# A change to a kernel

A Trainium2 kernel in Tile. Each change is traced through the code before it is run; then its result is given, and at the end why.

## The inputs

From the reference program:

~~~python
D_MODEL = 1024
BATCH = 1
SEQ = 256
DEPTH = 2
N_META = 16
CHUNK = 64
PAD_FRONT = (-N_META) % CHUNK
BRANCH_WIDTH = 512
N_BRANCH = 4
D_FF = 4 * D_MODEL
NORM_EPS = 1e-6
RET_HEADS = 4
RET_DK = 64
RET_DV = 128
RET_ROPE_BASE = 10000.0
S5_GROUP = 16
S5_GROUPS = BRANCH_WIDTH // S5_GROUP
S5_STATE = 64
SSD_HEADDIM = 64
SSD_HEADS = BRANCH_WIDTH // SSD_HEADDIM
SSD_GROUPS = 2
SSD_STATE = 128
SSD_CONV = 4
SSD_CONV_DIM = BRANCH_WIDTH + 2 * SSD_GROUPS * SSD_STATE
HG_HEADS = 4
HG_DK = BRANCH_WIDTH // HG_HEADS
HG_DV = BRANCH_WIDTH // HG_HEADS
IN_SIZES = (RET_HEADS * RET_DK, RET_HEADS * RET_DK, RET_HEADS * RET_DV, RET_HEADS * RET_DV,
            BRANCH_WIDTH,
            BRANCH_WIDTH, SSD_CONV_DIM, SSD_HEADS,
            HG_HEADS * HG_DK, HG_HEADS * HG_DK, HG_HEADS * HG_DV, HG_HEADS * HG_DV,
            N_BRANCH * D_MODEL)
IN_DIM = sum(IN_SIZES)
kernel_name = 'hybrid_ret_s5_ssd_hgrn2_trunk'
_first_inputs = setup_inputs
~~~

The reference program's inputs, by name, type and shape:

~~~text
x: float32 [1, 256, 1024]
meta_tokens: float32 [16, 1024]
w_in: float32 [2, 1024, 9736]
w_branch: float32 [2, 4, 512, 1024]
w_out: float32 [2, 1024, 1024]
norm_pre_mix: float32 [2, 1024]
norm_post_mix: float32 [2, 1024]
norm_pre_mlp: float32 [2, 1024]
norm_post_mlp: float32 [2, 1024]
w_up: float32 [2, 1024, 4096]
w_down: float32 [2, 4096, 1024]
ret_gn_w: float32 [2, 512]
s5_lam_re: float32 [2, 32, 64]
s5_lam_im: float32 [2, 32, 64]
s5_b_re: float32 [2, 32, 64, 16]
s5_b_im: float32 [2, 32, 64, 16]
s5_c_re: float32 [2, 32, 16, 64]
s5_c_im: float32 [2, 32, 16, 64]
s5_d: float32 [2, 512]
s5_log_step: float32 [2, 32]
s5_glu_w: float32 [2, 512, 1024]
s5_glu_b: float32 [2, 1024]
ssd_conv_w: float32 [2, 4, 1024]
ssd_conv_b: float32 [2, 1024]
ssd_dt_bias: float32 [2, 8]
ssd_a_log: float32 [2, 8]
ssd_d: float32 [2, 8]
ssd_norm_w: float32 [2, 512]
hgrn_lb: float32 [2, 512]
hgrn_norm_w: float32 [2, 512]
~~~

## The kernel

This version passes the check below. Parts that the changes do not touch are left out, as marked.

~~~python
from contextlib import ExitStack, nullcontext
import numpy as np
import concourse.bass as bass
import concourse.tile as tile
from concourse import mybir
from concourse._compat import with_exitstack
F32 = mybir.dt.float32
F32R = mybir.dt.float32r
I32 = mybir.dt.int32
AF = mybir.ActivationFunctionType
ALU = mybir.AluOpType
PSUM = bass.MemoryType.PSUM
D = 1024
DEPTH = 2
NMETA = 16
T = 272
NX = 256
EPS = 1e-6
CH = 64
O_RQ, O_RK, O_RV, O_RG = 0, 256, 512, 1024
O_S5, O_SZ, O_XBC, O_DT = 1536, 2048, 2560, 3584
O_HQ, O_HF, O_HI, O_HG = 3592, 4104, 4616, 5128
O_GATE = 5640
B_S5, B_HG, B_SSD, B_RET = 1, 3, 2, 0
def chunk_order():
    order = []
    for l in range(DEPTH):
        def win(off, n):
            return [("in", l, off + 128 * i) for i in range(n)]
        def gates(n):
            return win(O_GATE + n * D, 8)
        def branch(n):
            return [("br", l, n, m) for m in range(0, 8, 2)]
        order += win(O_HF, 4) + win(O_HQ, 4) + win(O_HI, 4) + win(O_XBC, 8) + win(O_S5, 4) + win(O_HG, 4)
        order += gates(B_HG) + win(O_SZ, 4) + branch(B_HG) + gates(B_SSD)
        order += win(O_RQ, 2) + win(O_RK, 2) + win(O_RV, 4) + branch(B_SSD) + win(O_RG, 4) + gates(B_RET)
        order += gates(B_S5) + [("glu", l, i) for i in range(4)] + branch(B_RET) + branch(B_S5)
        order += [("out", l, m) for m in range(8)]
        order += [("up", l, m) for m in range(32)]
        order += [("dn", l, m, c) for m in range(8) for c in range(4)]
    return order
ORDER = chunk_order()
GRP = 1
PARAMS = {}
# ... lines 45 to 50 left out
NPAR = _n
CONSTS = {}
# ... lines 53 to 57 left out
NCONST = _n
SSDC = {"inde": (0, 384), "indo": (384, 384), "rm": (768, 272), "rst": (1040, 272)}
NSSDC = 1312
NST, NHI, NLO = 3, 3, 2
PD, PS = 1500, 400
HN, FP = 3000, 3000
RES_DVE, RES_END = 6, 6
RES_PE = ("mb", "mb", "mc")
STORE = ((3, 5), (6, 8), (5, 6))
HOLD = 2
OK = 4
HL, EH = (2, 3), (3, 4)
AK, WARM = 5, 14
LH, LO, LU = (2,), (2,), (2,)
ENG = mybir.EngineType
LEVELS = (0, 1, 2, 4, 8, 16, 32)
def shape_constants():
    f = np.float32
    p = np.arange(128)
    c = np.zeros((128, NCONST), f)
    def put(name, a):
        o, w = CONSTS[name]
        c[:, o:o + w] = a
# ... lines 81 to 127 left out
def layout(inp):
# ... lines 129 to 157 left out
    def put(l, name, v):
        o, n = PARAMS[name]
        par[l, :, o:o + n] = v
    def cols(v):
        return v.reshape(-1, 128).T
    for l in range(DEPTH):
# ... lines 164 to 174 left out
        put(l, "s5d", np.tile(a["s5_d"][l].reshape(16, 32), (1, 4)).T)
# ... lines 176 to 191 left out
EXP_C = (1.9875691500e-4, 1.3981999507e-3, 8.3334519073e-3, 4.1665795894e-2, 1.6666665459e-1, 5.0000001201e-1)
MAGIC = 12582912.0
PIO2 = (1.5703125, 4.83751296997e-4, 7.54978995489e-8)
SIN_C = (-1.9515295891e-4, 8.3321608736e-3, -1.6666654611e-1)
COS_C = (2.443315711809948e-5, -1.388731625493765e-3, 4.166664568298827e-2)
GELU_A, GELU_B = 0.7978845608028654, 0.044715
class Net:
    def __init__(self, ctx, tc, io, dbg=None):
        self.tc, self.nc, self.io, self.dbg = tc, tc.nc, io, dbg or {}
        nc = self.nc
        pool = lambda n, b=1, **k: ctx.enter_context(tc.tile_pool(name=n, bufs=b, **k))
        self.cp = pool("cp")
        self.wp = pool("wp")
        self.xp = pool("xp")
        self.tp = pool("tp")
        self.sp = pool("sp")
        self.pg = pool("pg", 3, space=PSUM)
        self.pm = pool("pm", 2, space=PSUM)
        self.uid = 0
        self.h = self.cp.tile([128, 8, T], F32, name="h")
        self.cst = self.cp.tile([128, NCONST], F32, name="cst")
        self.par = self.cp.tile([128, DEPTH, NPAR], F32, name="par")
        self.lvl = self.cp.tile([128, len(LEVELS), 128], mybir.dt.uint8, name="lvl")
        hv = io["h"].rearrange("p (k t) -> p k t", k=8)
        with tc.high_priority(offset=30000):
            nc.sync.dma_start(out=self.par, in_=io["par"])
        with tc.high_priority(offset=10000):
            for k in range(0, 8, 2):
                nc.sync.dma_start(out=self.h[:, k:k + 2], in_=hv[:, k:k + 2])
        self.wi = 0
        self.wq = []
        self.hold = {}
    def slot(self, k, shape, dt=F32):
        self.uid += 1
        return self.tp.tile(shape, dt, tag=f"S{k}", bufs=1, name=f"S{k}_{self.uid}")
    def s5t(self, tag):
        self.uid += 1
        return self.xp.tile([128, 1088], F32, tag=tag, bufs=1, name=f"{tag}_{self.uid}")
    def load_after(self, out, in_, dep):
        self.nc.gpsimd.tensor_copy(out[(slice(None),) + (slice(0, 1),) * (len(out.shape) - 1)],
                                   dep[(slice(None),) + (slice(0, 1),) * (len(out.shape) - 1)])
        self.nc.scalar.dma_start(out=out, in_=in_)
    def t1(self, shape, dt=F32, tag="T1", bufs=6):
        self.uid += 1
        return self.sp.tile(shape, dt, tag=tag, bufs=bufs, name=f"{tag}_{self.uid}")
    def bank(self, tag="ma"):
        self.uid += 1
        return self.pm.tile([128, 512], F32, tag=tag, bufs={"ma": 2, "mb": 2, "mc": 1}[tag], name=f"{tag}_{self.uid}")
    def gbank(self):
        self.uid += 1
        return self.pg.tile([128, 512], F32, tag="g", name=f"g_{self.uid}")
    def c(self, name):
        o, w = CONSTS[name]
        return self.cst[:, o:o + w]
    def p(self, l, name, i=None):
        o, w = PARAMS[name]
        return self.par[:, l, o:o + w] if i is None else self.par[:, l, o + i:o + i + 1]
    def dump(self, name, ap):
        if name in self.dbg:
            self.nc.sync.dma_start(out=self.dbg[name], in_=ap)
    def behind(self, *key):
        return self.tc.issue_after(self.hold[key].ins) if key in self.hold else nullcontext()
    def chunk(self, *want):
        nc = self.nc
        assert ORDER[self.wi] == want, (ORDER[self.wi], want)
        if not self.wq:
            with self.tc.high_priority(offset=PD if self.wi else 20000):
                g = self.wi // GRP
                if g == 6:
                    lv = self.slot(7, [128, len(LEVELS), 128], I32)
                    nc.sync.dma_start(out=lv, in_=self.io["lvl"].rearrange("p (l s) -> p l s", l=len(LEVELS)))
                    nc.gpsimd.tensor_copy(self.lvl, lv)
                st = self.wp.tile([128, 1024], F32, tag="wst", bufs=NST, name=f"wst{g}")
                nc.sync.dma_start(out=st, in_=self.io["w"][g])
                self.wq = [st]
        st = self.wq.pop(0)
        with self.tc.high_priority(offset=PS):
            hi = self.wp.tile([128, 1024], F32R, tag="whi", bufs=NHI, name=f"whi{self.wi}")
            lo = self.wp.tile([128, 1024], F32R, tag="wlo", bufs=NLO, name=f"wlo{self.wi}")
            with self.behind(self.wi, 0):
                a = nc.scalar.activation(hi, st, AF.Copy)
            with self.behind(self.wi, 1):
                nc.vector.tensor_tensor(out=lo, in0=st, in1=hi.bitcast(F32), op=ALU.subtract)
            if self.wi == 0:
                self.begin = a
        self.wi += 1
        return hi, lo
    def gemm(self, out, w, wk, x, xk, n, start=True, stop=True, after=None, late=False):
        hi, lo = w
        at = x if callable(x) else lambda k: (x[0][:, k, x[2]], x[1][:, k, x[2]])
        for k in range(n):
            a = hi[:, (wk + k) * 128:(wk + k + 1) * 128]
            b = lo[:, (wk + k) * 128:(wk + k + 1) * 128]
            r, s = at(xk + k)
            st, en = start and k == 0, stop and k == n - 1
            with self.tc.issue_after(after[1].ins) if after and k == after[0] else nullcontext():
                self.nc.tensor.matmul(out, lhsT=a, rhs=r, start=st, stop=False)
            self.nc.tensor.matmul(out, lhsT=a, rhs=s, start=False, stop=False)
            if not late:
                end = self.nc.tensor.matmul(out, lhsT=b, rhs=r, start=False, stop=en)
        if late:
            for k in range(n):
                end = self.nc.tensor.matmul(out, lhsT=lo[:, (wk + k) * 128:(wk + k + 1) * 128], rhs=at(xk + k)[0],
                                            start=False, stop=stop and k == n - 1)
        return end
    def proj(self, l, off, x, n=T, late=False, after=None):
        ps = self.gbank()[:, :n]
        self.gemm(ps, self.chunk("in", l, off), 0, x, 0, 8, late=late, after=after)
        return ps
    def split(self, src, hi, lo, scale=1.0):
        nc = self.nc
        nc.scalar.activation(hi, src, AF.Copy, scale=scale)
        if scale == 1.0:
            nc.vector.tensor_tensor(out=lo, in0=src, in1=hi.bitcast(F32), op=ALU.subtract)
        else:
            nc.vector.scalar_tensor_tensor(out=lo, in0=src, scalar=scale, in1=hi.bitcast(F32), op0=ALU.mult,
                                           op1=ALU.subtract)
    def rsqrt(self, ps, n, r, eps=True, table=None):
        a = self.nc.scalar.activation(r, ps, AF.Ln, scale=1.0 / n, bias=self.eps if eps else 0.0)
        if table:
            with self.tc.issue_after(a.ins):
                self.tables(table)
        self.act = self.nc.scalar.activation(r, r, AF.Exp, scale=-0.5)
    def tables(self, name):
        self.tc.keep_in_program_order(self.nc.scalar.preload_act_table_set(name))
    def xhl(self, l, nm):
        return (self.xp.tile([128, 8, T], F32R, tag="xh", name=f"xh_{nm}{l}"),
                self.xp.tile([128, 8, T], F32R, tag="xl", name=f"xl_{nm}{l}"))
    def run(self):
        nc = self.nc
        self.eps = self.cp.tile([128, 1], F32, name="eps")
        nc.vector.memset(self.eps, EPS)
        nc.scalar.preload_act_table_set("natural_log")
        self.kpad = [self.cp.tile([128, 2, 384], F32, name=f"kpad{i}") for i in range(2)]
        self.onesr = self.cp.tile([128, 128], F32R, name="onesr")
        self.vpad = [self.cp.tile([128, 512], F32, name=f"vpad{i}") for i in range(2)]
# ... lines 328 to 332 left out
        for _ in range(WARM):
            nc.tensor.matmul(ps, lhsT=z, rhs=z, start=True, stop=True)
        for l in range(DEPTH):
            self.layer(l)
    def layer(self, l):
        nc = self.nc
        last = l == DEPTH - 1
        t0 = NMETA if last else 0
        N = T - t0
        full, sl = slice(0, T), slice(t0, T)
        h = self.h
        if l == 0:
            with self.tc.high_priority(offset=1440):
                nc.sync.dma_start(out=self.cst, in_=self.io["cst"])
            self.pre = self.pre_tiles(0, "npre", full, False)
            with self.tc.high_priority(offset=3000):
                for k in range(8):
                    for f in self.pre[2]:
                        f(k)
            self.hold.update({(2, 0): self.sq, (1, 1): self.add, (2, 1): self.add})
        nh, nl, _, ps = self.pre
        ps = ps()
        xh, xl = self.xhl(l, "u")
        r = self.t1([128, T], tag="rs", bufs=2)
        with self.tc.high_priority(offset=3000):
            self.rsqrt(ps, D, r, table="exp_and_others" if l == 0 else None)
            if l:
                self.tables("exp_and_others")
            if EH[l]:
                self.hold[self.wi + EH[l], 0] = self.act
        def norm():
            for k in range(8):
                u = self.t1([128, T], tag="sq", bufs=3)
                nc.vector.scalar_tensor_tensor(out=u, in0=h[:, k], scalar=self.p(l, "npre", k), in1=r, op0=ALU.mult,
                                               op1=ALU.mult)
                self.split(u, xh[:, k], xl[:, k])
        u_raw = lambda k: (nh(k), nl(k))
        u_all, u_sl = (xh, xl, full), (xh, xl, sl)
        hg = self.hgrn_in(l, u_raw, r, norm, t0)
        if l == 0:
            self.scalars()
        yhg = self.hgrn(l, hg)
        ysd = self.ssd(l, self.ssd_in(l, u_all))
        if l == 0:
            self.s5_params()
        s5y = self.s5(l, self.s5_in(l, u_all))
        g = self.gate_silu(l, O_HG, u_sl, N, 5)
        yhg = self.finish(l, "hg", yhg, self.hf(l, "hgn"), g, sl)
        G = self.gates(l, B_HG, u_sl, N, (3, 4))
        z = self.gate_silu(l, O_SZ, u_sl, N, 1)
        self.acc = self.xp.tile([128, 8, T], F32, tag="big", name=f"acc{l}")
        self.merge(l, B_HG, yhg, G, sl, True)
        ysd = self.ssd_fin(l, ysd, z, sl)
        if not last:
            idle, self.ahead = self.s5_prep(l + 1, 0)
        G = self.gates(l, B_SSD, u_sl, N, (10, 12))
        rt = self.ret_in(l, u_all, t0)
        self.merge(l, B_SSD, ysd, G, sl, False)
        yr = self.ret(l, rt)
        yr = self.finish(l, "ret", yr, self.hf(l, "gnw"), self.gate_silu(l, O_RG, u_sl, N, 5), sl)
        G = self.gates(l, B_RET, u_sl, N, (3, 4))
        G5 = self.gates(l, B_S5, u_sl, N, (10, 12))
        s5y = self.glu(l, s5y, (8, 2), sl)
        self.merge(l, B_RET, yr, G, sl, False)
        self.merge(l, B_S5, s5y, G5, sl, False)
        mh, ml = self.xhl(l, "m")
        for k in range(8):
            self.split(self.acc[:, k, sl], mh[:, k, sl], ml[:, k, sl], scale=0.5)
        first = []
        def project(m, ps):
            first.append(self.gemm(ps, self.chunk("out", l, m), 0, (mh, ml, sl), 0, 8,
                                   after=(OK, first[0]) if m == 1 else None, late=m in LO))
        mw, ps = self.sums_of(l, "npost", N, project)
        nh, nl, fs, ps2 = self.pre_tiles(l, "npm", sl, True)
        self.residual(mw, ps, sl, fs)
        if not last:
            self.fill(idle[0])
        ps = ps2()
        e4, e2 = (self.t1([128, T], tag=t, bufs=b)[:, :N] for t, b in (("e4", 1), ("tmp", 4)))
# ... lines 412 to 414 left out
        for m in range(32):
            ps = self.gbank()[:, :N]
            self.gemm(ps, self.chunk("up", l, m), 0, lambda k: (nh(k), nl(k)), 0, 8, late=m in LU)
            if m % 4 == 0:
                i = m // 2
                hid.append(tuple(self.slot(k, [128, 4, T], F32R) if k < 15 else
                                 self.xp.tile([128, 4, T], F32R, tag="yh", name=f"hid{l}") for k in (i, i + 1)))
# ... lines 422 to 424 left out
            nc.gpsimd.tensor_tensor(out=q, in0=a, in1=a, op=ALU.mult)
            self.split(q, hid[-1][0][:, m % 4, :N], hid[-1][1][:, m % 4, :N])
        def down(m, ps):
            for c in range(4):
                w = self.chunk("dn", l, m, c)
                for i in range(2):
                    a, b = hid[2 * c + i]
                    self.gemm(ps, w, 4 * i, (a, b, slice(0, N)), 0, 4, start=(c == 0 and i == 0),
                              stop=(c == 3 and i == 1))
        dw, ps = self.sums_of(l, "npom", N, down, e4)
        if last:
            fs = None
        else:
            self.pre = self.pre_tiles(l + 1, "npre", full, False)
            fs = self.pre[2]
        self.residual(dw, ps, sl, fs, eps=False)
        if not last:
            self.fill(idle[1])
    def pre_tiles(self, l, wname, sl, big):
        nc = self.nc
# ... lines 445 to 451 left out
        acc, last, seen = self.t1([128, T], tag="ssq", bufs=2)[:, :n], {}, []
        def hi(k):
            nc.scalar.activation(nh(k), self.h[:, k, sl], AF.Copy, scale=self.p(l, wname, k))
        def sq(k):
            last["q"] = q = self.t1([128, T], tag="sq", bufs=3)[:, :n] if seen else acc
            self.sq = nc.scalar.activation(q, self.h[:, k, sl], AF.Square)
            if 0 < len(seen) < 7:
                e = nc.gpsimd if l or big else nc.vector
                self.add = e.tensor_tensor(out=acc, in0=acc, in1=q, op=ALU.add)
            seen.append(k)
        def lo(k):
            nc.vector.scalar_tensor_tensor(out=nl(k), in0=self.h[:, k, sl], scalar=self.p(l, wname, k),
                                           in1=nh(k).bitcast(F32), op0=ALU.mult, op1=ALU.subtract)
        def sums():
            ps = self.bank("ma")[:, :n]
            with self.tc.high_priority(offset=3000):
                nc.tensor.matmul(ps, lhsT=self.c("ones"), rhs=acc, start=True, stop=False)
                self.ones = nc.tensor.matmul(ps, lhsT=self.c("ones"), rhs=last["q"], start=False, stop=True)
            return ps
        return nh, nl, (hi, sq, lo), sums
    def sums_of(self, l, wname, N, mm, extra=None):
        nc = self.nc
        big = self.xp.tile([128, 8, T], F32, tag="big", name=f"big_{wname}{l}")
# ... lines 475 to 494 left out
    def fill(self, f):
        with self.tc.high_priority(offset=FP):
            f(self.tc.issue_after(self.ones.ins), self.tc.issue_after(self.act.ins))
    def residual(self, mw, ps, sl, fs, eps=True):
        nc = self.nc
        r = self.t1([128, T], tag="rs", bufs=2)[:, :sl.stop - sl.start]
        out = self.io["out"].rearrange("p (k t) -> p k t", k=8)
        def mul(e, k):
            e.tensor_tensor(out=mw[:, k], in0=mw[:, k], in1=r, op=ALU.mult)
        def add(e, k):
            e.tensor_tensor(out=self.h[:, k, sl], in0=self.h[:, k, sl], in1=mw[:, k], op=ALU.add)
# ... lines 506 to 541 left out
    def store(self, out, mw, sl, m, n):
        d = self.nc.sync.dma_start(out=out[:, 0:m], in_=mw[:, 0:m])
        for a, b in STORE:
            with self.tc.issue_after(d.ins):
                d = self.nc.sync.dma_start(out=out[:, a:b], in_=self.h[:, a:b, sl])
    def gates(self, l, n, u, N, gs):
        G = [self.slot(k, [128, 4, T]) for k in gs]
        for m in range(8):
            ps = self.proj(l, O_GATE + n * D + m * 128, u, N)
            self.nc.scalar.activation(G[m // 4][:, m % 4, :N], ps, AF.Tanh, scale=0.5)
        return G
    def merge(self, l, n, y, G, sl, first):
        nc = self.nc
        N = sl.stop - sl.start
        for m in range(8):
            g = G[m // 4][:, m % 4, :N]
            if m % 2 == 0:
                w = self.chunk("br", l, n, m)
            ps = self.gbank()[:, :N]
            self.gemm(ps, w, 4 * (m % 2), (y[0], y[1], sl), 0, 4)
            a = self.acc[:, m, sl]
            if first:
                nc.vector.scalar_tensor_tensor(out=a, in0=g, scalar=1.0, in1=ps, op0=ALU.add, op1=ALU.mult)
            else:
                t = self.t1([128, T], tag="tmp", bufs=4)[:, :N]
                nc.vector.scalar_tensor_tensor(out=t, in0=g, scalar=1.0, in1=ps, op0=ALU.add, op1=ALU.mult)
                nc.gpsimd.tensor_tensor(out=a, in0=a, in1=t, op=ALU.add)
    def gate_silu(self, l, off, u, N, k):
        nc = self.nc
        g = self.slot(k, [128, 4, T])[:, :, :N]
        for i in range(4):
            ps = self.proj(l, off + 128 * i, u, N)
            nc.scalar.activation(g[:, i], ps, AF.Tanh, scale=0.5)
            nc.vector.scalar_tensor_tensor(out=g[:, i], in0=g[:, i], scalar=1.0, in1=ps, op0=ALU.add, op1=ALU.mult)
        return g
    def ypair(self, l, nm):
        return (self.xp.tile([128, 4, T], F32R, tag="yh", bufs=1, name=f"yh_{nm}{l}"),
                self.xp.tile([128, 4, T], F32R, tag="yl", bufs=1, name=f"yl_{nm}{l}"))
    def turn(self, out, x, rhs=None):
        if rhs is None:
            self.nc.tensor.transpose(out, x, self.c("ident"))
        else:
            self.nc.tensor.matmul(out, lhsT=x, rhs=rhs, start=True, stop=True)
    def tokens(self, fm, rhs, dst01, dst2, tag="ma"):
        nc = self.nc
        ps = self.bank(tag).rearrange("p (s e) -> p s e", s=4)
        for s in range(2):
            self.turn(ps[:, s], fm[:, 128 * s:128 * s + 128], rhs)
        self.turn(ps[0:16, 2], fm[:, 256:272], rhs)
        nc.scalar.activation(dst01, ps[:, 0:2], AF.Copy)
        nc.scalar.activation(dst2, ps[0:16, 2], AF.Copy)
    def scores(self, *many, rows=128):
        nc = self.nc
        for s, (c0, q0) in enumerate(((0, 0), (272, 128), (416, 256))):
            for ps, k, q, base in many:
                b = slice(base, base + rows)
                nc.tensor.matmul(ps[:, c0:c0 + T - q0], lhsT=k[b, 128 * s:128 * s + 128], rhs=q[b, q0:T], start=True,
                                 stop=True)
    def attend(self, *many):
        nc = self.nc
        for s, (t, p0) in enumerate(((0, 0), (128, 272), (256, 416))):
            for out, v01, v2, P in many:
                nc.tensor.matmul(out[:, t:T], lhsT=v01[s] if s < 2 else v2, rhs=P[:, p0:p0 + T - t], start=s == 0,
                                 stop=s == 2)
    def total(self, ps, x):
        hi, lo = (self.t1([128, T], F32R, tag=t, bufs=b) for t, b in (("tmp", 4), ("sq", 3)))
        self.split(x, hi, lo)
        self.nc.tensor.matmul(ps, lhsT=self.onesr, rhs=hi, start=True, stop=False)
        self.nc.tensor.matmul(ps, lhsT=self.onesr, rhs=lo, start=False, stop=True)
    def headnorms(self, y, sq, r):
        nc = self.nc
        for hd in range(4):
            ps = self.bank()[:, :T]
            self.total(ps, sq[hd])
            a = nc.scalar.activation(r[:, hd], ps, AF.Copy)
        self.rsqrts([r[:, 0:2], r[:, 2:4]], 128, a)
        nc.vector.tensor_tensor(out=y, in0=y, in1=r, op=ALU.mult)
    def rsqrts(self, rs, n, after):
        sc = self.nc.scalar
        with self.tc.high_priority(offset=HN):
            for name, f, kw in (("natural_log", AF.Ln, dict(scale=1.0 / n, bias=self.eps)),
                                ("exp_and_others", AF.Exp, dict(scale=-0.5))):
                with self.tc.issue_after(after.ins):
                    t = sc.preload_act_table_set(name)
                with self.tc.issue_after(t.ins):
                    for r in rs:
                        after = sc.activation(r, r, f, **kw)
    def finish(self, l, nm, y, w, gate, sl):
        nc = self.nc
        yh, yl = self.ypair(l, nm)
        for i in range(4):
            yi = y[:, i, sl]
            nc.vector.scalar_tensor_tensor(out=yi, in0=yi, scalar=w[:, i:i + 1], in1=gate[:, i], op0=ALU.mult,
                                           op1=ALU.mult)
            self.split(yi, yh[:, i, sl], yl[:, i, sl])
        self.dump(f"y_{nm}h_{l}", yh.bitcast(F32))
        self.dump(f"y_{nm}l_{l}", yl.bitcast(F32))
        return yh, yl
    def hf(self, l, name):
        o, w = PARAMS[name]
        o -= PARAMS["gnw"][0]
        return self.half[:, l, o:o + w]
    def scalars(self):
# ... lines 645 to 648 left out
        self.half = self.cp.tile([128, DEPTH, n], F32, name="half")
        v.tensor_scalar(out=self.half, in0=self.par[:, :, o:o + n], scalar1=0.5, scalar2=None, op0=ALU.mult)
        e = self.cp.tile([128, 24], F32, name="lbt")
# ... lines 652 to 666 left out
        self.stp = self.cp.tile([128, DEPTH, 17], F32, name="stp")
        o = PARAMS["ls"][0]
        self.exp_acc(self.stp, self.par[:, :, o:o + 17], [DEPTH, 17])
    def exp_acc(self, out, src, shape):
# ... lines 671 to 673 left out
        w = self.sp.tile([128, 5, 34], F32, tag="ex", bufs=1, name=f"ex{self.uid}")
# ... lines 675 to 689 left out
    def s5_params(self):
        nc = self.nc
        v = nc.vector
        DD = [128, DEPTH, 16]
# ... lines 694 to 698 left out
        def tt(o, a, b, op):
            v.tensor_tensor(out=o, in0=a, in1=b, op=op)
        def ts(o, a, s1, op0, s2=None, op1=None):
            if op1 is None:
                v.tensor_scalar(out=o, in0=a, scalar1=s1, scalar2=None, op0=op0)
            else:
                v.tensor_scalar(out=o, in0=a, scalar1=s1, scalar2=s2, op0=op0, op1=op1)
# ... lines 706 to 754 left out
        pw = self.cp.tile([128, 2, 5, DEPTH, 16], F32, name="s5p")
# ... lines 756 to 759 left out
        def cmul(oR, oI, aR, aI, bR, bI):
            tt(oR, aR, bR, ALU.mult)
            tt(d, aI, bI, ALU.mult)
            tt(oR, oR, d, ALU.subtract)
            tt(oI, aR, bI, ALU.mult)
            tt(d, aI, bR, ALU.mult)
            tt(oI, oI, d, ALU.add)
        P = lambda i: (pw[:, 0, i], pw[:, 1, i])
# ... lines 768 to 770 left out
        c5 = self.cp.tile([128, 2, 4, DEPTH, 16], F32, name="s5c")
# ... lines 772 to 789 left out
        self.eb = self.cp.tile([128, 2, DEPTH, 16, 8], F32, name="s5eb")
        self.ea = self.cp.tile([128, 2, DEPTH, 16, 9], F32, name="s5ea")
# ... lines 792 to 816 left out
        m4 = self.cp.tile([128, DEPTH, 16], F32, name="s5m")
# ... lines 818 to 820 left out
    def s5_table(self, l, b, slot):
# ... lines 822 to 824 left out
        E = [slot[:, 288 * i:288 * i + 288].rearrange("p (q a b) -> p q a b", q=4, a=9) for i in range(2)]
        tm = slot[:, 576:864].rearrange("p (q a b) -> p q a b", q=4, a=9)
        A = [self.ea[:, r, l, pr].unsqueeze(3).to_broadcast(sh) for r in range(2)]
        B = [self.eb[:, r, l, pr].unsqueeze(2).to_broadcast(sh) for r in range(2)]
# ... lines 829 to 835 left out
    def s5_prep(self, l, b, after=None):
        nc = self.nc
        v, g = nc.vector, nc.gpsimd
        pr = slice(4 * b, 4 * b + 4)
        raw = self.s5t("s5a")
        with self.tc.issue_after(after.ins) if after else nullcontext():
            nc.scalar.dma_start(out=raw[:, 0:512], in_=self.io["bc"][l][:, 512 * b:512 * b + 512])
        R4 = raw[:, 0:512].rearrange("p (a q x) -> p a q x", a=4, q=4)
        def outer(e, f, x, out, tmp, r):
            n = f.shape[2]
            sh = [128, 4, n, 32]
            F = [f[:, i, :, l, pr].rearrange("p n q -> p q n").unsqueeze(3).to_broadcast(sh) for i in range(2)]
            X = [x[:, i].unsqueeze(2).to_broadcast(sh) for i in range(2)]
            e.tensor_tensor(out=out, in0=X[r], in1=F[0], op=ALU.mult)
            e.tensor_tensor(out=tmp, in0=X[1 - r], in1=F[1], op=ALU.mult)
            e.tensor_tensor(out=out, in0=out, in1=tmp, op=ALU.add if r else ALU.subtract)
        view = lambda a: a.rearrange("p (q n x) -> p q n x", q=4, n=4)
        bs = self.s5t("s5g")[:, 0:1024].rearrange("p (r q n x) -> p r q n x", r=2, q=4, n=4)
        for r in range(2):
            outer(v, self.c5, R4[:, 0:2], bs[:, r], view(raw[:, 512:1024]), r)
        slot = [self.s5t(t) for t in ("s5b", "s5c", "s5d")]
        tab = self.s5t("s5e")
        tab2 = slot[2][:, 0:512]
        E = self.s5_table(l, b, tab)
        cx = [c[:, 0:640].rearrange("p (q n x) -> p q n x", q=4, n=5) for c in slot[:2]]
        outer(v, self.pw[:, :, 1:5], R4[:, 2:4], cx[0][:, :, 1:5], view(raw[:, 512:1024]), 0)
        outer(g, self.pw[:, :, 1:5], R4[:, 2:4], cx[1][:, :, 1:5], view(tab2), 1)
        for r in range(2):
            nc.scalar.activation(cx[r][:, :, 0], R4[:, 2 + r], AF.Copy)
        st = slot[2][:, 512:1064].rearrange("p (r q c) -> p r q c", r=2, q=4)
        z = [slot[i][:, o:o + 272].rearrange("p (q c) -> p q c", q=4) for i, o in ((0, 640), (1, 768))]
        ki = slot[2][:, 0:512].rearrange("p (q s x) -> p q s x", q=4, s=4)
        bi = self.s5t("s5f")[:, 0:1024].rearrange("p (r q x) -> p r q x", r=2, q=4)
        nb = slot[1][:, 640:768].rearrange("p (q x) -> p q x", q=4)
        nc.scalar.activation(nb, bs[:, 1, :, 3], AF.Copy, scale=-1.0)
        def kd(pe=nullcontext(), act=nullcontext()):
            kp = self.bank("mc")[0:32].rearrange("p (q d x) -> p q d x", q=4, d=4)
            with pe:
                for q in range(4):
                    nc.tensor.matmul(kp[:, q], lhsT=bs[:, 0, q, 3], rhs=cx[0][:, q, 0:4], start=True, stop=False)
                    nc.tensor.matmul(kp[:, q], lhsT=nb[:, q], rhs=cx[1][:, q, 0:4], start=False, stop=True)
            for s in range(1, 4):
                g.memset(ki[32 * s:32 * s + 32, :, 0:s], 0.0)
            with act:
                for s in range(4):
                    nc.scalar.activation(ki[32 * s:32 * s + 32, :, s:4], kp[:, :, 0:4 - s], AF.Copy)
        def bt(pe=nullcontext(), act=nullcontext()):
            tp = [self.bank("mb").rearrange("p (q x) -> p q x", q=4) for r in range(2)]
            with pe:
                for r in range(2):
                    for q in range(4):
                        self.turn(tp[r][:, q], bs[:, r, q].rearrange("p s x -> p (s x)"))
            with act:
                for r in range(2):
                    nc.scalar.activation(bi[:, r], tp[r], AF.Copy)
        return (kd, bt), (bi, ki, cx, E, st, z)
    def s5_in(self, l, u):
        nc = self.nc
        uf = self.early[:, 0:4].rearrange("p a (c s) -> p a c s", s=4)
        for i in range(4):
            ps = self.proj(l, O_S5 + 128 * i, u)
            nc.scalar.activation(uf[:, i], ps.rearrange("p (c s) -> p c s", s=4), AF.Copy)
        W = self.slot(9, [128, 4, 4, 68])
        for q in range(4):
            for s in range(4):
                o, i = W[32 * s:32 * s + 32, :, q, :], uf[32 * q:32 * q + 32, :, :, s]
                if q % 2:
                    nc.vector.tensor_copy(o, i)
                else:
                    nc.scalar.activation(o, i, AF.Copy)
        return W.rearrange("p a q c -> p (a q) c")
    def s5(self, l, W):
        yf = self.slot(6, [128, 4, 68, 4])
        for b in range(4):
            Y = self.cmy[:, 2:4].rearrange("p a (q c) -> p (a q) c", q=4)
            if l and b == 0:
                prep = self.ahead
            else:
                fs, prep = self.s5_prep(l, b, self.decay if l and b == 1 else self.begin)
                for f in fs:
                    f()
            self.s5_run(l, b, W, prep, Y[:, 4 * (b % 2):4 * (b % 2) + 4])
            if b % 2:
                self.s5_out(b - 1, Y, yf)
        yf = yf.rearrange("p a c s -> p a (c s)")
        gh, gl = self.slot(9, [128, 4, T], F32R), self.slot(7, [128, 4, T], F32R)
        for i in range(4):
            self.split(yf[:, i], gh[:, i], gl[:, i])
        return gh, gl
    def s5_run(self, l, b, W, prep, Y):
        nc = self.nc
        v, g = nc.vector, nc.gpsimd
        bi, ki, cx, E, st, z = prep
        pr = slice(4 * b, 4 * b + 4)
        V = []
        for r in range(2):
            vp = self.bank("mb")[:, :T].rearrange("p (q c) -> p q c", q=4)
            for q in range(4):
                nc.tensor.matmul(vp[:, q], lhsT=bi[:, r, q], rhs=W[:, 4 * b + q], start=True, stop=True)
            V.append(vp)
        eR, eI = E
        ta = self.slot(7, [128, 4, 4, 68])
        a1, a2, a3, a4 = (ta[:, i] for i in range(4))
        v.tensor_tensor(out=a1, in0=V[0], in1=eR, op=ALU.mult)
        v.tensor_tensor(out=a2, in0=V[1], in1=eI, op=ALU.mult)
        v.tensor_tensor(out=a3, in0=V[1], in1=eR, op=ALU.mult)
        v.tensor_tensor(out=a4, in0=V[0], in1=eI, op=ALU.mult)
        g.tensor_tensor(out=a1, in0=a1, in1=a2, op=ALU.add)
        v.tensor_tensor(out=a3, in0=a3, in1=a4, op=ALU.subtract)
        m4 = a2
        g.tensor_scalar(out=m4, in0=self.m4[:, l, pr].unsqueeze(2).to_broadcast([128, 4, 68]), scalar1=1.0, scalar2=None,
                        op0=ALU.mult)
        g.memset(m4[:, :, 0:1], 0.0)
        fl = lambda a: a.rearrange("p q c -> p (q c)")
        for zz, aa in zip(z, (a1, a3)):
            v.tensor_tensor_scan(out=fl(zz), data0=fl(m4), data1=fl(aa), initial=0.0, op0=ALU.mult, op1=ALU.add)
        g.memset(st[:, :, :, 0:1], 0.0)
        sR, sI = st[:, 0, :, 1:69], st[:, 1, :, 1:69]
        g.tensor_tensor(out=a1, in0=z[0], in1=eR, op=ALU.mult)
        v.tensor_tensor(out=a2, in0=z[1], in1=eI, op=ALU.mult)
        v.tensor_tensor(out=sR, in0=a1, in1=a2, op=ALU.subtract)
        g.tensor_tensor(out=a3, in0=z[0], in1=eI, op=ALU.mult)
        v.tensor_tensor(out=a4, in0=z[1], in1=eR, op=ALU.mult)
        v.scalar_tensor_tensor(out=sI, in0=a3, scalar=-1.0, in1=a4, op0=ALU.mult, op1=ALU.subtract)
        du = a1
        g.tensor_tensor(out=du, in0=W[:, pr], in1=self.p(l, "s5d")[:, pr].unsqueeze(2).to_broadcast([128, 4, 68]),
                        op=ALU.mult)
        yp = self.bank("mb")[:, :T].rearrange("p (q c) -> p q c", q=4)
        for q in range(4):
            nc.tensor.matmul(yp[:, q], lhsT=ki[:, q].rearrange("p s x -> p (s x)"), rhs=W[:, 4 * b + q],
                             start=True, stop=False)
            for r in range(2):
                nc.tensor.matmul(yp[:, q], lhsT=cx[r][:, q, 1:5].rearrange("p s x -> p (s x)"),
                                 rhs=st[:, r, q, 0:68], start=False, stop=(r == 1))
        v.tensor_tensor(out=Y, in0=yp, in1=du, op=ALU.add)
    def s5_out(self, b, Y, yf):
        nc = self.nc
        Y = Y.rearrange("p q c -> p (q c)")
        nc.scalar.activation(Y, Y, AF.Gelu_apprx_tanh)
        G = Y.rearrange("p (a q c) -> p a q c", a=2, q=4)
        for q in range(4):
            for s in range(4):
                o, i = yf[32 * q:32 * q + 32, b:b + 2, :, s], G[32 * s:32 * s + 32, :, q, :]
                if q % 2:
                    nc.vector.tensor_copy(o, i)
                else:
                    nc.scalar.activation(o, i, AF.Copy)
    def glu(self, l, x, ks, sl):
        nc = self.nc
        N = sl.stop - sl.start
        yh, yl = (self.slot(k, [128, 4, T], F32R) for k in ks)
        t = self.slot(6, [128, 4, T])[:, :, :N]
        hb = self.hf(l, "glub")
        for m in range(4):
            w = self.chunk("glu", l, m)
            pa, pb = self.gbank()[:, :N], self.gbank()[:, :N]
            self.gemm(pa, w, 0, (*x, sl), 0, 4)
            self.gemm(pb, w, 4, (*x, sl), 0, 4)
            a, th = t[:, 2 * (m % 2)], t[:, 2 * (m % 2) + 1]
            nc.scalar.activation(a, pa, AF.Identity, scale=0.5, bias=hb[:, m:m + 1])
            nc.scalar.activation(th, pb, AF.Tanh, scale=0.5, bias=hb[:, 4 + m:5 + m])
            nc.vector.scalar_tensor_tensor(out=a, in0=th, scalar=1.0, in1=a, op0=ALU.add, op1=ALU.mult)
            self.split(a, yh[:, m, sl], yl[:, m, sl])
        self.dump(f"y_s5h_{l}", yh.bitcast(F32))
        self.dump(f"y_s5l_{l}", yl.bitcast(F32))
        return yh, yl
    def hgrn_in(self, l, raw, r, norm, t0):
        nc = self.nc
        v, g = nc.vector, nc.gpsimd
        F = self.slot(0, [128, 4, T])
        kgs, qs, qgs = (self.slot(k, [128, 4, T]) for k in (1, 2, 3))
        KG, Q, QG = ([a[:, 0:2], a[:, 2:4]] for a in (kgs, qs, qgs))
        y = self.slot(8, [128, 4, T])
        for i in range(4):
            second = l == 0 and i == 1
            ps = self.proj(l, O_HF + 128 * i, raw, late=i in LH or second, after=(AK, self.ones) if second else None)
            f = F[:, i]
            a = v.tensor_tensor(out=f, in0=ps, in1=r, op=ALU.mult)
            if i == 0 and HL[l]:
                self.hold[self.wi + HL[l], 1] = a
            nc.scalar.activation(f, f, AF.Tanh, scale=0.5)
            a, b = (0.5, 0.5) if l == 0 else (self.omlb[:, i:i + 1], self.lb[:, i:i + 1])
# ... lines 1018 to 1037 left out
    def hgrn(self, l, hg):
# ... lines 1039 to 1044 left out
        slot, at = self.slot(5, [128, 1088]), 0
# ... lines 1046 to 1054 left out
        PP = [self.slot(6 + hp, [128, 2, 432]) for hp in range(2)]
# ... lines 1056 to 1137 left out
    def ssd_in(self, l, u):
        nc = self.nc
        v, g = nc.vector, nc.gpsimd
        self.early = self.xp.tile([128, 8, T], F32, tag="big", name=f"early{l}")
        wd = self.sp.tile([128, 8, 8], F32, tag="wd", bufs=1, name=f"wd{l}")
        with self.tc.issue_after(self.begin.ins):
            nc.scalar.dma_start(out=wd, in_=self.io["wdt"][l].rearrange("p (k h) -> p k h", k=8))
        wdh = self.wp.tile([128, 1024], F32R, tag="whi", bufs=NHI, name=f"wdh{l}")
        wdl = self.wp.tile([128, 1024], F32R, tag="wlo", bufs=NLO, name=f"wdl{l}")
# ... lines 1147 to 1153 left out
        s1 = self.xp.tile([128, 4, T], F32, tag="yh", name=f"dts{l}")
# ... lines 1155 to 1165 left out
        sca, slot = self.slot(9, [128, 2, 384]), self.xp.tile([128, 1088], F32, tag="yl", name=f"dtc{l}")
# ... lines 1167 to 1174 left out
        LR = self.slot(12, [128, 1088], F32R)
        L = [LR[:, 384 * i:384 * i + 384] for i in range(2)]
        R = LR[:, 768:768 + T]
# ... lines 1178 to 1188 left out
        dk = self.sp.tile([128, 3, 8], F32, tag="dk", bufs=1, name=f"dk{l}")
        tp = self.bank("mb").rearrange("p (s h r) -> p s h r", s=4, h=8)
# ... lines 1191 to 1197 left out
        self.cmy = self.slot(11, [128, 4, T])
# ... lines 1199 to 1222 left out
    def ssd(self, l, sd):
        nc = self.nc
        v, g = nc.vector, nc.gpsimd
        L, R, xs, bm, cm, v01, v2 = sd
        yt = self.slot(0, [128, 4, T])
        sm = self.early[:, 4:8].rearrange("p a t -> p (a t)")[:, 0:864].rearrange("p (g c) -> p g c", g=2)
        for gr in range(2):
            ps = self.bank("mb")[:, :432]
            self.scores((ps, bm[:, gr], cm[:, gr], 0))
            v.tensor_tensor(out=sm[:, gr], in0=ps, in1=self.c("m432"), op=ALU.mult)
        for gr in range(2):
            mts = (2 * gr, 2 * gr + 1)
            EE = [self.slot(13 + mt % 2, [128, 2, 432]) for mt in mts]
            for hh in range(2):
                sg = [self.bank("mb")[:, :432] for _ in mts]
                self.scores(*[(p, L[hh], R, 32 * mt) for p, mt in zip(sg, mts)], rows=32)
                for p, ee in zip(sg, EE):
                    E = ee[:, hh]
                    nc.scalar.activation(E, p, AF.Relu, scale=-1.0)
                    self.decay = nc.scalar.activation(E, E, AF.Exp, scale=-1.0)
                    g.tensor_tensor(out=E, in0=E, in1=sm[:, gr], op=ALU.mult)
            for ee, mt in zip(EE, mts):
                yp = self.bank("mb")[:, :T]
                self.attend(*[(yp[64 * hh:64 * hh + 64], [v01[:, s, 2 * mt + hh] for s in range(2)], v2[:, 2 * mt + hh],
                               ee[:, hh]) for hh in range(2)])
                v.scalar_tensor_tensor(out=yt[:, mt], in0=xs[:, mt], scalar=self.hf(l, "sd")[:, mt:mt + 1], in1=yp,
                                       op0=ALU.mult, op1=ALU.add)
        return yt
    def ssd_fin(self, l, yt, z, sl):
        nc = self.nc
        v, g = nc.vector, nc.gpsimd
        yh, yl = self.ypair(l, "ssd")
        N = sl.stop - sl.start
        r, sq = (self.slot(k, [128, 4, T])[:, :, :N] for k in (13, 14))
        for gr in range(2):
            for tl in range(2):
                mt = 2 * gr + tl
                y = yt[:, mt, sl]
                v.tensor_tensor(out=y, in0=y, in1=z[:, mt], op=ALU.mult)
                nc.scalar.activation(sq[:, mt], y, AF.Square)
            g.tensor_tensor(out=sq[:, 2 * gr], in0=sq[:, 2 * gr], in1=sq[:, 2 * gr + 1], op=ALU.add)
            ps = self.bank("ma")[:, :N]
            nc.tensor.matmul(ps, lhsT=self.c("ones"), rhs=sq[:, 2 * gr], start=True, stop=True)
            a = nc.scalar.activation(r[:, gr], ps, AF.Copy)
        self.rsqrts([r[:, 0], r[:, 1]], 256, a)
        for mt in range(4):
            y = yt[:, mt, sl]
            v.scalar_tensor_tensor(out=y, in0=y, scalar=self.p(l, "ssdn", mt), in1=r[:, mt // 2], op0=ALU.mult,
                                   op1=ALU.mult)
            self.split(y, yh[:, mt, sl], yl[:, mt, sl])
        self.dump(f"y_ssdh_{l}", yh.bitcast(F32))
        self.dump(f"y_ssdl_{l}", yl.bitcast(F32))
        return yh, yl
    def ret_in(self, l, u, t0):
        nc = self.nc
        g = nc.gpsimd
        qk = self.slot(1, [128, 4, T])
        if t0:
            g.memset(qk[:, 0:2, 0:t0], 0.0)
        for i in range(4):
            a = t0 if i < 2 else 0
            ps = self.proj(l, (O_RQ, O_RQ + 128, O_RK, O_RK + 128)[i], (u[0], u[1], slice(a, T)), T - a)
            nc.scalar.activation(qk[:, i, a:T], ps, AF.Copy)
        rot = [self.slot(k, [128, 4, T]) for k in (8, 2)]
        for i in range(2):
            self.load_after(rot[i], self.io["rot"].rearrange("p (c k t) -> p c k t", c=2, k=4)[:, i], qk[:, 0:1, 0:1])
        sw = self.slot(13, [128, 4, T])
        for q in range(4):
            a, b = slice(32 * q, 32 * q + 32), slice(32 * (q ^ 1), 32 * (q ^ 1) + 32)
            g.tensor_tensor(out=sw[b], in0=qk[a], in1=rot[1][a], op=ALU.mult)
        g.tensor_tensor(out=qk, in0=qk, in1=rot[0], op=ALU.mult)
        qf, k = self.slot(14, [128, 4, T]), self.kpad[1]
        q = qf[:, 0:2]
        g.tensor_tensor(out=q, in0=qk[:, 0:2], in1=sw[:, 0:2], op=ALU.add)
        g.tensor_tensor(out=k[:, :, 0:T], in0=qk[:, 2:4], in1=sw[:, 2:4], op=ALU.add)
        v01, v2 = self.slot(0, [128, 2, 4, 128]), self.vpad[0].rearrange("p (i e) -> p i e", i=4)
        for i in range(4):
            ps = self.proj(l, O_RV + 128 * i, u)
            fm = qf[:, 2 + i % 2]
            nc.scalar.activation(fm, ps, AF.Copy)
            self.tokens(fm, self.c("cen"), v01[:, :, i], v2[0:16, i])
        return q, k, v01, v2
    def ret(self, l, rt):
        nc = self.nc
        q, k, v01, v2 = rt
        y = self.slot(13, [128, 4, T])
        PP = [self.slot(k, [128, 2, 432]) for k in (8, 2)]
        sq, r = self.slot(11, [128, 4, T]), self.slot(1, [128, 4, T])
        for pair in range(2):
            ps = [self.bank()[:, :432] for _ in range(2)]
            self.scores(*[(p, k[:, pair], q[:, pair], 64 * i) for i, p in enumerate(ps)], rows=64)
            for i, p in enumerate(ps):
                nc.vector.tensor_tensor(out=PP[pair][:, i], in0=p, in1=self.c("m432"), op=ALU.mult)
            for i in range(2):
                hd = 2 * pair + i
                yp = self.bank("mb")[:, :T]
                self.attend((yp, [v01[:, s, hd] for s in range(2)], v2[:, hd], PP[pair][:, i]))
                nc.scalar.activation(sq[:, hd], yp, AF.Square)
                nc.scalar.activation(y[:, hd], yp, AF.Copy)
        self.headnorms(y, [sq[:, hd] for hd in range(4)], r)
        return y
@with_exitstack
def trunk(ctx, tc, io, dbg=None):
    Net(ctx, tc, io, dbg).run()
def kernel(**inputs):
    import concourse.bacc as _bacc
    from concourse.bass_utils import run_bass_kernel_spmd as _run
    nc = _bacc.Bacc("TRN2", target_bir_lowering=False, num_devices=1)
    arrays = {f"in_{k}": v for k, v in layout(inputs).items()}
    io = {k[3:]: nc.dram_tensor(k, v.shape, mybir.dt.from_np(v.dtype), kind="ExternalInput").ap()
          for k, v in arrays.items()}
    io["out"] = nc.dram_tensor("out_0", (128, 8 * NX), F32, kind="ExternalOutput").ap()
    with tile.TileContext(nc, schedule_with_timeline_sim=True) as tc:
        trunk(tc, io)
    r = _run(nc, [arrays], core_ids=[0])
# ... lines 1338 to 1340 left out
~~~

## The check

Each version is built for the chip and then run in the instruction-level simulator with its race detector on. The run must end, and the outputs must be finite and agree with the reference within bounds. A version can fail by a data race, a semaphore race, a deadlock, NaN or inf, wrong values, a read of memory that it has not written, or a refusal by the build. The simulator fills memory that was never written with NaN and refuses most reads of bytes that still belong to an earlier tile. Tile gives a tile its slot at its first write; tiles of one tag take their slots in the order in which the code first writes them, while other ready work may be reordered; a deadlock over slots is found when the kernel is built.

## Change 1, to the kernel above

~~~diff
--- before.py
+++ after.py
@@ -68,6 +68,7 @@
 OK = 4
 HL, EH = (2, 3), (3, 4)
 AK, WARM = 5, 14
+S5_AT = (0, 3, 5, 8), 10
 LH, LO, LU = (2,), (2,), (2,)
 ENG = mybir.EngineType
 LEVELS = (0, 1, 2, 4, 8, 16, 32)
@@ -221,6 +222,8 @@
         self.wi = 0
         self.wq = []
         self.hold = {}
+        self.stages = []
+        self.last = None
     def slot(self, k, shape, dt=F32):
         self.uid += 1
         return self.tp.tile(shape, dt, tag=f"S{k}", bufs=1, name=f"S{k}_{self.uid}")
@@ -254,6 +257,8 @@
     def chunk(self, *want):
         nc = self.nc
         assert ORDER[self.wi] == want, (ORDER[self.wi], want)
+        while self.stages and self.stages[0][0] <= self.wi:
+            self.stages.pop(0)[1]()
         if not self.wq:
             with self.tc.high_priority(offset=PD if self.wi else 20000):
                 g = self.wi // GRP
@@ -293,6 +298,7 @@
             for k in range(n):
                 end = self.nc.tensor.matmul(out, lhsT=lo[:, (wk + k) * 128:(wk + k + 1) * 128], rhs=at(xk + k)[0],
                                             start=False, stop=stop and k == n - 1)
+        self.last = end
         return end
     def proj(self, l, off, x, n=T, late=False, after=None):
         ps = self.gbank()[:, :n]
@@ -375,7 +381,7 @@
         ysd = self.ssd(l, self.ssd_in(l, u_all))
         if l == 0:
             self.s5_params()
-        s5y = self.s5(l, self.s5_in(l, u_all))
+        self.s5(l, self.s5_in(l, u_all))
         g = self.gate_silu(l, O_HG, u_sl, N, 5)
         yhg = self.finish(l, "hg", yhg, self.hf(l, "hgn"), g, sl)
         G = self.gates(l, B_HG, u_sl, N, (3, 4))
@@ -392,7 +398,8 @@
         yr = self.finish(l, "ret", yr, self.hf(l, "gnw"), self.gate_silu(l, O_RG, u_sl, N, 5), sl)
         G = self.gates(l, B_RET, u_sl, N, (3, 4))
         G5 = self.gates(l, B_S5, u_sl, N, (10, 12))
-        s5y = self.glu(l, s5y, (8, 2), sl)
+        assert not self.stages
+        s5y = self.glu(l, self.s5_end(), (8, 2), sl)
         self.merge(l, B_RET, yr, G, sl, False)
         self.merge(l, B_S5, s5y, G5, sl, False)
         mh, ml = self.xhl(l, "m")
@@ -905,23 +912,35 @@
                     nc.scalar.activation(o, i, AF.Copy)
         return W.rearrange("p a q c -> p (a q) c")
     def s5(self, l, W):
+        nc = self.nc
         yf = self.slot(6, [128, 4, 68, 4])
-        for b in range(4):
-            Y = self.cmy[:, 2:4].rearrange("p a (q c) -> p (a q) c", q=4)
+        Y = self.cmy[:, 2:4].rearrange("p a (q c) -> p (a q) c", q=4)
+        now = {}
+        def prep(b):
             if l and b == 0:
-                prep = self.ahead
+                now["fs"], now["prep"] = (), self.ahead
             else:
-                fs, prep = self.s5_prep(l, b, self.decay if l and b == 1 else self.begin)
-                for f in fs:
-                    f()
-            self.s5_run(l, b, W, prep, Y[:, 4 * (b % 2):4 * (b % 2) + 4])
+                now["fs"], now["prep"] = self.s5_prep(l, b, self.decay if l and b == 1 else self.begin)
+        def products(b):
+            for f in now["fs"]:
+                f(self.tc.issue_after(self.last.ins))
+        def states(b):
+            now["run"] = self.s5_run(l, b, W, now["prep"], Y[:, 4 * (b % 2):4 * (b % 2) + 4])
+            next(now["run"])
+        def outputs(b):
+            next(now["run"])
             if b % 2:
                 self.s5_out(b - 1, Y, yf)
-        yf = yf.rearrange("p a c s -> p a (c s)")
-        gh, gl = self.slot(9, [128, 4, T], F32R), self.slot(7, [128, 4, T], F32R)
-        for i in range(4):
-            self.split(yf[:, i], gh[:, i], gl[:, i])
-        return gh, gl
+        def end():
+            yv = yf.rearrange("p a c s -> p a (c s)")
+            gh, gl = self.slot(9, [128, 4, T], F32R), self.slot(7, [128, 4, T], F32R)
+            for i in range(4):
+                self.split(yv[:, i], gh[:, i], gl[:, i])
+            return gh, gl
+        self.s5_end = end
+        for b in range(4):
+            for at, f in zip(S5_AT[0], (prep, products, states, outputs)):
+                self.stages.append((self.wi + b * S5_AT[1] + at, lambda f=f, b=b: f(b)))
     def s5_run(self, l, b, W, prep, Y):
         nc = self.nc
         v, g = nc.vector, nc.gpsimd
@@ -931,7 +950,8 @@
         for r in range(2):
             vp = self.bank("mb")[:, :T].rearrange("p (q c) -> p q c", q=4)
             for q in range(4):
-                nc.tensor.matmul(vp[:, q], lhsT=bi[:, r, q], rhs=W[:, 4 * b + q], start=True, stop=True)
+                with self.tc.issue_after(self.last.ins):
+                    nc.tensor.matmul(vp[:, q], lhsT=bi[:, r, q], rhs=W[:, 4 * b + q], start=True, stop=True)
             V.append(vp)
         eR, eI = E
         ta = self.slot(7, [128, 4, 4, 68])
@@ -960,14 +980,17 @@
         du = a1
         g.tensor_tensor(out=du, in0=W[:, pr], in1=self.p(l, "s5d")[:, pr].unsqueeze(2).to_broadcast([128, 4, 68]),
                         op=ALU.mult)
+        yield
         yp = self.bank("mb")[:, :T].rearrange("p (q c) -> p q c", q=4)
         for q in range(4):
-            nc.tensor.matmul(yp[:, q], lhsT=ki[:, q].rearrange("p s x -> p (s x)"), rhs=W[:, 4 * b + q],
-                             start=True, stop=False)
+            with self.tc.issue_after(self.last.ins):
+                nc.tensor.matmul(yp[:, q], lhsT=ki[:, q].rearrange("p s x -> p (s x)"), rhs=W[:, 4 * b + q],
+                                 start=True, stop=False)
             for r in range(2):
                 nc.tensor.matmul(yp[:, q], lhsT=cx[r][:, q, 1:5].rearrange("p s x -> p (s x)"),
                                  rhs=st[:, r, q, 0:68], start=False, stop=(r == 1))
         v.tensor_tensor(out=Y, in0=yp, in1=du, op=ALU.add)
+        yield
     def s5_out(self, b, Y, yf):
         nc = self.nc
         Y = Y.rearrange("p q c -> p (q c)")
@@ -1307,7 +1330,7 @@
         q, k, v01, v2 = rt
         y = self.slot(13, [128, 4, T])
         PP = [self.slot(k, [128, 2, 432]) for k in (8, 2)]
-        sq, r = self.slot(11, [128, 4, T]), self.slot(1, [128, 4, T])
+        sq, r = self.slot(4, [128, 4, T]), self.slot(1, [128, 4, T])
         for pair in range(2):
             ps = [self.bank()[:, :432] for _ in range(2)]
             self.scores(*[(p, k[:, pair], q[:, pair], 64 * i) for i, p in enumerate(ps)], rows=64)
~~~

### Trace

1. The hunks in order.
- `S5_AT = (0, 3, 5, 8), 10`: stage offsets and stride.
- `__init__`: `self.stages`, `self.last`.
- `chunk`: pops every stage whose index is `<= self.wi` before the weight load.
- `gemm`: records `self.last = end`.
- `layer`: `s5` only registers stages; `s5_end()` is called at `glu`, after `assert not self.stages`.
- `s5`: tiles `yf` (S6), `W` (S9), `Y` in `cmy` (S11), tags s5a to s5g, banks mb and mc; `gh`, `gl` (S9, S7) move into `end`.
- `s5_run`: becomes a generator; `issue_after(self.last.ins)` on `vp` and `yp` matmuls; `ta` (S7) lives across the yield.
- `ret`: `sq` moves from S11 to S4.

2. At which chunks do the stages fire? Let w be `self.wi` at the `s5` call, just after `win(O_S5, 4)`. From `chunk_order`, relative to w: HG 0-3, gates(HG) 4-11, SZ 12-15, branch(HG) 16-19, gates(SSD) 20-27, RQ/RK 28-31, RV 32-35, branch(SSD) 36-39, RG 40-43, gates(RET) 44-51, gates(S5) 52-59, glu 60.
Stages (prep, products, states, outputs): b=0 at 0, 3, 5, 8; b=1 at 10, 13, 15, 18; b=2 at 20, 23, 25, 28; b=3 at 30, 33, 35, 38. The list is ascending and empties at 38, so the assert at 60 holds. Each generator has two yields and gets two `next` calls, so no StopIteration arises.

3. Is `products` legal? `f(self.tc.issue_after(self.last.ins))` passes one context to each of `kd` and `bt` as `pe`, created afresh for each call and entered once. `act` stays the default `nullcontext()`. `self.last` is set by the first `gemm`, long before w. The edge points to an earlier-traced PE matmul, so on its own it forms no cycle.

4. Where does the look-ahead now fall? In `layer`, `idle, self.ahead = self.s5_prep(l + 1, 0)` stands after `ssd_fin` and before `self.gates(l, B_SSD, ...)`. The last chunk before it is 18 or 19 (branch HG) and the next is 20. In the passing code all four layer-0 blocks were traced before this line. Now only b=0 and b=1 are. `prep(2)` fires at chunk 20, immediately after it, and `prep(3)` at 30.

5. Which tiles does the look-ahead write at once? `s5t` allocates with `tag=tag, bufs=1`. In the body of `s5_prep`:
- `raw` (s5a): the DMA.
- `bs` (s5g): `outer(v, self.c5, ..., bs[:, r], ...)`.
- slot[0] (s5b): `cx[0]`.
- slot[1] (s5c): `cx[1]` and `nb`.
- slot[2] (s5d): `view(tab2)` as scratch.
- `tab` (s5e): passed to `s5_table`, whose writing lines are left out.
`bi` (s5f) is only allocated there. Its first write is in `bt`.

6. When are those look-ahead tiles last used? `kd` reads `bs`, `nb` and `cx`, and is traced at `self.fill(idle[0])`, after the first `residual` of layer 0. `bt` reads `bs` and writes `bi` at `fill(idle[1])`. `cx`, `ki`, `st` and `z` are used by `s5_run` of layer 1, b=0, through `now["prep"] = self.ahead`. So the look-ahead tiles of s5g, s5b, s5c and s5d keep their single slots until the end of layer 0 or into layer 1.

7. Can `prep(2)` of layer 0 get its slots? It allocates new tiles of s5a, s5g, s5b, s5c, s5d, s5e and s5f. Tiles of one tag are first written in code order. For s5g the order is L0b0, L0b1, look-ahead, L0b2, L0b3. The write `outer(..., bs[:, r], ...)` of L0b2 therefore needs the look-ahead `bs` released. That needs `kd` and `bt` of `idle` to have run. s5a is freed within `s5_prep`, since `raw` is read only there, so that tag does not block. s5g, s5b, s5c and s5d do.

8. Do the look-ahead's readers depend on L0b2? `fill` calls `f(self.tc.issue_after(self.ones.ins), self.tc.issue_after(self.act.ins))`. At `fill(idle[0])`, `self.act` is the most recent `rsqrt` Exp. Whether `residual` sets it lies in omitted lines, so this edge is not relied on. The data path through layer 1 is mostly printed:
- The look-ahead s5b tile holds `cx[0]`, read by the `yp` matmul `lhsT=cx[r][:, q, 1:5]` of layer 1, b=0.
- That matmul accumulates after `rhs=W[:, 4 * b + q]` and reads `st`, which derives from layer 1's `W`.
- `W` comes from `s5_in(1, u_all)`, which comes from `h` after layer 0's residuals.
- `h` needs `self.acc`, which needs `merge(l, B_S5, s5y, ...)`, `glu` and `s5_end`.
- `s5_end` reads `yf[:, 2:4]`, written by `s5_out(2, Y, yf)` from the L0b2 and L0b3 runs.
- Those runs read their own `cx[0]`, whose first write waits for the s5b slot.
The chain closes on itself: L0b2's s5b tile waits for the look-ahead tile's release, and that release waits for a result computed from L0b2. With `bufs=1` and the first-write order fixed, no schedule breaks it. s5c and s5d give the same cycle.

9. The remaining single-slot tags.
- S11: `cmy` holds `Y` until `s5_out(2, ...)` at chunk 38, and `ret` is traced after chunk 39. `sq` now takes S4. The previous S4 tile is `G[1]` of gates(HG), last read in the merge at 16-19. The next is `G[1]` of gates(RET) at 44 and later, which waits only for `headnorms`. This tag closes.
- S9: `W` is last read in `outputs(3)` at 38, and `gh` is first written at 60.
- S7: the `ta` tiles follow one another at 5, 15, 25 and 35, each last read through `du` at +3. `gl` follows at 60.
- S6: `yf` is first written at 18 and last read in `end`. `glu`'s `t` is written afterwards.
- S6 and S7 are also used by `hgrn` as `PP`, traced before `s5`; the body is left out.

10. PSUM. `states(3)` fires at chunk 35 inside `ret_in`, whose `tokens` uses tag ma. The two `vp` banks (mb, bufs 2) are read by the four `tensor_tensor` lines before the yield, and `yp` is written and read within `outputs`. No mb tile spans a stage. `kp` (mc) is drained inside `kd`. For `yp[:, q]`, each group of three matmuls ends before the next `start=True` in code order, but the new edges hold back only the `ki` matmul, and the two accumulating ones follow it on the same output. No collision or bit clash shows in the printed lines.

11. Weighing. The only certain fault is the slot cycle of steps 7 and 8. It follows from the unmoved look-ahead `s5_prep(1, 0)` now being traced before blocks 2 and 3 of layer 0. It does not depend on timing, and a deadlock over slots is found at build, before any value is computed. The asserts hold and no new operand is illegal, so a refusal for another reason is unlikely to come first. The forecast is a deadlock reported when the kernel is built.

Verdict before the run: it deadlocks (chance of passing: 3 in 100).

### Result

The version deadlocked.

~~~text
DeadlockException: Deadlock detected!
Tile s5e_219_2794 (needed by I-2795, InstTensorTensor from kernel.py::836) is waiting for a slot of tag 's5e' of pool 'xp' (bufs=1); all of that tag's slots are held by s5e_209_2762.
Tile s5d_218_2793 (needed by I-3020, InstMemset from kernel.py::972) is waiting for a slot of tag 's5d' of pool 'xp' (bufs=1); all of that tag's slots are held by s5d_208_2761.
Tile s5a_239_3203 (needed by I-3204, InstDMACopy from kernel.py::849) is waiting for a slot of tag 's5a' of pool 'xp' (bufs=1); all of that tag's slots are held by s5a_214_2782.
Tile S9_333_4454 (needed by I-4456, InstActivation from kernel.py::309) is waiting for a slot of tag 'S9' of pool 'tp' (bufs=1); all of that tag's slots are held by S9_142_1802.
Tile s5c_217_2792 (needed by I-2804, InstTensorTensor from kernel.py::856) is waiting for a slot of tag 's5c' of pool 'xp' (bufs=1); all of that tag's slots are held by s5c_207_2760.
Tile s5g_215_2784 (needed by I-2785, InstTensorTensor from kernel.py::856) is waiting for a slot of tag 's5g' of pool 'xp' (bufs=1); all of that tag's slots are held by s5g_205_2752.
Tile s5b_216_2791 (needed by I-2801, InstTensorTensor from kernel.py::856) is waiting for a slot of tag 's5b' of pool 'xp' (bufs=1); all of that tag's slots are held by s5b_206_2759.
Tile g_322_4164 (needed by I-4171, InstMatmult from kernel.py::293) is waiting for a slot of tag 'g' of pool 'pg' (bufs=3); all of that tag's slots are held by g_319_4068, g_320_4100, g_321_4132.
Tile wlo77_4234 (needed by I-4236, InstTensorTensor from kernel.py::279) is waiting for a slot of tag 'wlo' of pool 'wp' (bufs=2); all of that tag's slots are held by wlo75_4168, wlo76_4202.
Tile wst80_4327 (needed by I-4328, InstDMACopy from kernel.py::270) is waiting for a slot of tag 'wst' of pool 'wp' (bufs=3); all of that tag's slots are held by wst77_4231, wst78_4263, wst79_4295.
[cut]
~~~

## Trying a fix

Steps 7 and 8 found it: s5g_205 to s5e_209 are the look-ahead's, s5g_215 to s5e_219 those of `prep(2)`. The look-ahead must follow the last stage, at chunk 38; `merge(l, B_SSD, ...)` ends at 39. Moving it needs no further SBUF.

~~~diff
--- before.py
+++ after.py
@@ -390,9 +390,9 @@
         self.merge(l, B_HG, yhg, G, sl, True)
         ysd = self.ssd_fin(l, ysd, z, sl)
-        if not last:
-            idle, self.ahead = self.s5_prep(l + 1, 0)
         G = self.gates(l, B_SSD, u_sl, N, (10, 12))
         rt = self.ret_in(l, u_all, t0)
         self.merge(l, B_SSD, ysd, G, sl, False)
+        if not last:
+            idle, self.ahead = self.s5_prep(l + 1, 0)
         yr = self.ret(l, rt)
         yr = self.finish(l, "ret", yr, self.hf(l, "gnw"), self.gate_silu(l, O_RG, u_sl, N, 5), sl)
~~~

All four layer-0 blocks are then traced before the look-ahead, so each s5 tag passes from block 3 to the look-ahead and on to layer 1. `idle` is still set before both fills. No tile or byte is added. S4, S6, S7, S9 and S11 hand over in trace order. What remains is a fault that the deadlock hid, in values or order; the printed lines show none, so passing is likely. Chance of passing: 88 in 100.

The patched version passed the check.

The run confirms that the later place of the look-ahead removes the deadlock; the patched version was not run on a chip. The patch cures the fault and keeps every line of the change. The cause says "must follow the last stage, at chunk 38"; slot order asks only that it follow `prep(3)`, at chunk 30, so a place directly after `ret_in` would do, untested. The look-ahead is now traced after `gates(l, B_SSD, ...)`, `ret_in` and `merge(l, B_SSD, ...)`, where the kernel above traced it before them.

## Why change 1 failed

The rule comes from Tile's slot order and the code: `s5t` allocates with `bufs=1`, and tiles of one tag are first written in code order. A tile that waits for its slot must therefore not feed any use of the tile that holds it. Before the change, the `for b in range(4)` loop in `s5` traced all four blocks ahead of the look-ahead, so no block of layer 0 waited for it.

On a chip. The build stops while the instructions are being ordered, so no program exists and nothing reaches a chip.

The trace in hindsight. Steps 4, 7 and 8 decided it: step 4 placed the look-ahead before `prep(2)`, step 7 gave the order of first writes, and step 8 closed the cycle. Step 4 says that the last chunk before it "is 18 or 19"; branch(HG) takes chunks 16 to 19, so it is 19. Step 5 left s5e open because the writes of `s5_table` are left out; the message shows s5e held too. Step 7's claim that the look-ahead's s5a is freed holds: the holder is the `raw` of `prep(2)`, and a later tile waits. The moved `sq` of step 9 and the PSUM lines of step 10 are unchanged in the patched version, which passed.

To carry over. When a loop's blocks are deferred and traced later among other code, list every tag they allocate with its `bufs` (1 for each of s5a to s5g here) and check whether a prefetch now takes the same tag in between. If it holds the slot that a deferred block needs, and any of its readers depends on that block's output, the slots form a cycle.
